# A change to a kernel

A Trainium2 kernel in raw Bass. Each change is traced through the code before it is run; then its result is given, and at the end why.

## The inputs

From the reference program:

~~~python
D_MODEL = 1024
BATCH = 1
SEQ = 1024
DEPTH = 1
DEC_BATCH = 8
DEC_SEQ = 1
PAST_LEN = 2048
PAGE_SIZE = 128
GLA_HEADS = 4
GLA_DK = D_MODEL // 2 // GLA_HEADS
GLA_DV = D_MODEL // GLA_HEADS
GLA_RANK = 16
GLA_TAU = 16.0
GLA_CHUNK = 64
ATT_GROUPS = ((128, 1), (512, 4), (2048, 16))
N_GROUPS = 3
ATT_HEADS = 4
ATT_HD = 128
ATT_BLOCK = 128
ROPE_DIM = ATT_HD // 4
ROPE_THETA = 500000.0
PEER_HEADS = 8
PEER_NKEYS = 128
PEER_NEXPERTS = PEER_NKEYS * PEER_NKEYS
PEER_DQ = 128
PEER_TOPK = 16
PEER_BLOCK = 128
NORM_EPS = 1e-6
W_QA = GLA_HEADS * GLA_DK
W_VA = GLA_HEADS * GLA_DV
W_QB = N_GROUPS * ATT_HEADS * ATT_HD
W_OB = ATT_HEADS * ATT_HD
IN_WIDTHS = (W_QA, W_QA, W_VA, W_VA, GLA_RANK, W_QB, W_QB, W_QB, D_MODEL, D_MODEL)
IN_TOTAL = 2 * W_QA + 2 * W_VA + GLA_RANK + 3 * W_QB + 2 * D_MODEL
kernel_name = 'hybrid_gla_dilated_peer_step'
_drawn_inputs = setup_inputs
def setup_inputs(seed: int = 0) -> dict:
    key = jax.random.key(seed)
    ks = jax.random.split(key, 32)
    def nrm(k, shape, scale):
        return jax.random.normal(k, shape, jnp.float32) * scale
    def kv_shape(w):
        return (DEPTH, DEC_BATCH, min(w, PAST_LEN), 2, ATT_HEADS, ATT_HD)
    return {
        'x_prompt': nrm(ks[0], (BATCH, SEQ, D_MODEL), 1.0),
        'x_sample': nrm(ks[1], (DEC_BATCH, DEC_SEQ, D_MODEL), 1.0),
        'c_prompt': nrm(ks[2], (BATCH, D_MODEL), 1.0),
        'c_sample': nrm(ks[3], (DEC_BATCH, D_MODEL), 1.0),
        'state_gla': nrm(ks[4], (DEPTH, DEC_BATCH, GLA_HEADS, GLA_DK, GLA_DV), 0.3),
        'cache_kv_w128': nrm(ks[5], kv_shape(128), 1.0),
        'cache_kv_w512': nrm(ks[6], kv_shape(512), 1.0),
        'cache_kv_w2048': nrm(ks[7], kv_shape(2048), 1.0),
        'ada_w': nrm(ks[8], (DEPTH, D_MODEL, 6 * D_MODEL), 0.5 * D_MODEL ** -0.5),
        'ada_b': nrm(ks[9], (DEPTH, 6 * D_MODEL), 0.01),
        'norm1_g': 1.0 + nrm(ks[10], (DEPTH, D_MODEL), 0.05),
        'w_in': nrm(ks[11], (DEPTH, D_MODEL, IN_TOTAL), D_MODEL ** -0.5),
        'gla_a_w2': nrm(ks[12], (DEPTH, GLA_RANK, W_QA), GLA_RANK ** -0.5),
        'gla_a_b': nrm(ks[13], (DEPTH, W_QA), 0.1),
        'gla_gn_g': 1.0 + nrm(ks[14], (DEPTH, W_VA), 0.05),
        'w_branch_a': nrm(ks[15], (DEPTH, W_VA, D_MODEL), W_VA ** -0.5),
        'w_branch_b': nrm(ks[16], (DEPTH, W_OB, D_MODEL), W_OB ** -0.5),
        'w_out': nrm(ks[17], (DEPTH, D_MODEL, D_MODEL), D_MODEL ** -0.5),
        'norm2_g': 1.0 + nrm(ks[18], (DEPTH, D_MODEL), 0.05),
        'peer_wq': nrm(ks[19], (DEPTH, D_MODEL, PEER_HEADS * PEER_DQ), D_MODEL ** -0.5),
        'peer_k1': nrm(ks[20], (DEPTH, PEER_NKEYS, PEER_DQ // 2), (PEER_DQ // 2) ** -0.5),
        'peer_k2': nrm(ks[21], (DEPTH, PEER_NKEYS, PEER_DQ // 2), (PEER_DQ // 2) ** -0.5),
        'peer_u': nrm(ks[22], (DEPTH, PEER_NEXPERTS, D_MODEL), D_MODEL ** -0.5),
        'peer_v': nrm(ks[23], (DEPTH, PEER_NEXPERTS, D_MODEL), PEER_HEADS ** -0.5),
        'final_g': 1.0 + nrm(ks[24], (D_MODEL,), 0.05),
    }
def setup_inputs(seed=0):
    import zlib
    import numpy as np
    out = dict(_drawn_inputs(seed))
    spreads = {}
    factors = {'gla_gn_g': 7.807, 'norm2_g': 4.038}
    for name, (base, spread) in spreads.items():
        noise = np.random.default_rng([zlib.crc32(name.encode()), seed]).standard_normal(out[name].shape)
        drawn = base * np.exp(spread * noise) if base else spread * noise
        out[name] = jnp.asarray(drawn.astype(out[name].dtype))
    for name, factor in factors.items():
        out[name] = (out[name] * factor).astype(out[name].dtype)
    return out
~~~

## The kernel

This version passes the check below. Parts that the changes do not touch are left out, as marked.

~~~python
from contextlib import ExitStack
import numpy as np
import concourse.bass as bass
from concourse import mybir
from concourse.alu_op_type import AluOpType as ALU
F32 = mybir.dt.float32
BF16 = mybir.dt.bfloat16
U32 = mybir.dt.uint32
ACT = mybir.ActivationFunctionType
AX = mybir.AxisListType
P = 128
D = 1024
KD = D // P
SEQ = 1024
TILES = SEQ // P
NS = 8
ROWS = SEQ + NS
# ... lines 18 to 23 left out
AH, HD = 4, 128
NG = len(GROUPS)
QH = NG * AH
ROT = HD // 4 // 2
THETA = 500000.0
PH, NK, DQ, TOPK = 8, 128, 128, 16
EPS = 1e-6
# ... lines 31 to 43 left out
def at_least(eng, sem, value):
    if not isinstance(value, int) or value > 0:
        eng.wait_ge(sem, value)
def early(eng, value):
    if not isinstance(value, int):
        eng.compute_val(value)
    return value
def first_then_loop(eng, n, body):
    body(0)
    with eng.Fori(1, n) as i:
        body(i)
def chained(eng, sem, base=0):
    count = [0]
    def link(ins):
        count[0] += 1
        ins.then_inc(sem, 1)
        eng.wait_ge(sem, base + count[0])
    link.count = count
    return link
# ... lines 63 to 84 left out
C_ID, C_CAUSAL, C_RESTART, C_PICK, C_SLOT = 0, 128, 256, 384, 512
C_W = 528
class Ctx:
    def __init__(self, nc, stack, ins, outs, consts):
# ... lines 89 to 92 left out
        self.mod = nc.dram_tensor("mod_scratch", (1 + NS, 6 * D), F32).ap()
        self.mix = nc.dram_tensor("mix_scratch", (ROWS, GH * GV + AH * HD), F32).ap()
        self.x1 = nc.dram_tensor("x1_scratch", (ROWS, D), F32).ap()
        self.h2 = nc.dram_tensor("h2_scratch", (ROWS, D), F32).ap()
    def sem(self, name, kept=False):
        handle = self.nc.alloc_semaphore(name)
        if not kept:
            self.phase_sems.append(handle)
        return handle
# ... lines 102 to 107 left out
class Phase:
# ... lines 109 to 114 left out
    def sb(self, name, shape, dt=F32):
        return self.stack.enter_context(self.k.nc.sbuf_tensor(name, shape, dt))
    def ps(self, name, shape, dt=F32):
        return self.stack.enter_context(self.k.nc.psum_tensor(name, shape, dt))
def modulation(k, misc):
    nc = k.nc
    NB, U, W = 12, 3, 512
    M = 1 + NS
# ... lines 123 to 125 left out
    prod, summed, stored = k.sem("mod_product"), k.sem("mod_summed"), k.sem("mod_stored")
    k.cachecopy = cachecopy
    with k.phase() as f:
# ... lines 129 to 131 left out
        bias, mod = f.sb("ada_bias", [M, 6 * D]), f.sb("mod_sb", [M, 6 * D])
# ... lines 133 to 137 left out
            def _(sp):
                sp.dma_start(c9[0:1, :], k.i["c_prompt"]).then_inc(c_in, 16)
                sp.dma_start(c9[1:M, :], k.i["c_sample"]).then_inc(c_in, 16)
                sp.dma_start(misc[:, :], k.c["misc"]).then_inc(c_in, 16)
                sp.dma_start(bias[:, :], k.i["ada_b"].to_broadcast([M, 6 * D])).then_inc(c_in, 16)
                def step(j):
                    for u in range(U):
                        at_least(sp, prod, j * U + u + 1 - U)
                        sp.dma_start(w[u][:, :, :], wv[:, :, bass.ds(j * (U * W) + u * W, W)]).then_inc(w_in_[u], 16)
                first_then_loop(sp, NB // U, step)
                sp.wait_ge(summed, NB)
                sp.dma_start(k.mod, mod[:, :]).then_inc(stored, 16)
                sp.wait_ge(stored, 16)
            @block.scalar
            def _(act):
                act.wait_ge(c_in, 64)
                nc.scalar.activation(e9[:, :], c9[:, :], ACT.Exp, scale=-1.0).then_inc(act_s, 1)
            @block.vector
            def _(dve):
                dve.wait_ge(act_s, 1)
                link = chained(dve, silu_s)
                link(nc.vector.tensor_scalar_add(e9[:, :], e9[:, :], 1.0))
                link(nc.vector.reciprocal(s9[:, :], e9[:, :]))
                link(nc.vector.tensor_tensor(s9[:, :], s9[:, :], c9[:, :], ALU.mult))
                dve.wait_ge(tps, 1)
                nc.vector.tensor_copy(cT[:, :, :], pT[:, :, 0:M]).then_inc(tsb, 1)
                def step(j):
                    for u in range(U):
                        dve.wait_ge(prod, j * U + u + 1)
                        cols = bass.ds(j * (U * W) + u * W, W)
                        nc.vector.tensor_tensor(mod[:, cols], pm[u][:, :], bias[:, cols], ALU.add).then_inc(summed, 1)
                first_then_loop(dve, NB // U, step)
            @block.tensor
            def _(pe):
                pe.wait_ge(silu_s, 3)
                for c in range(KD):
                    last = nc.tensor.transpose(pT[:, c, 0:M], s9[:, c * P:(c + 1) * P], misc[0:M, C_ID:C_ID + M])
                last.then_inc(tps, 1)
                pe.wait_ge(tsb, 1)
                def step(j):
                    for u in range(U):
                        pe.wait_ge(w_in_[u], 16 * j + 16)
                        at_least(pe, summed, j * U + u + 1 - U)
                        for c in range(KD):
                            last = nc.tensor.matmul(pm[u][:, :], cT[:, c, :], w[u][:, c, :], start=(c == 0), stop=(c == KD - 1))
                        last.then_inc(prod, 1)
                first_then_loop(pe, NB // U, step)
def norm_and_project(k, misc):
    nc = k.nc
    W, U = 464, 3
    STEPS = INW // W
    assert STEPS * W == INW and STEPS % U == 0
    x_in, sqs, steps, h_made, hps, hev = (k.sem("n1_" + n) for n in ("loaded", "squares", "steps", "h_made", "hT_psum", "hT_ready"))
    gm_s, root = k.sem("n1_gain_steps"), k.sem("n1_root")
    w_l = [k.sem(f"win_loaded{u}") for u in range(U)]
    prod, evac, used, zout = k.sem("z_product"), k.sem("z_evacuated"), k.sem("win_used"), [k.sem(f"z_stored{u}") for u in range(U)]
    with k.phase() as f:
# ... lines 195 to 197 left out
        with k.phase() as f1:
# ... lines 199 to 201 left out
            junk, h = f1.sb("n1_junk", [P, 2, D]), f1.sb("n1_h", [P, 2, D])
            ss, rs = f1.sb("n1_ss", [P, TILES + 1]), f1.sb("n1_rs", [P, TILES + 1])
# ... lines 204 to 206 left out
                def _(sp):
                    sp.dma_start(mods[:, 0, :, :].rearrange("p a d -> p (a d)"), k.mod[0:1, 0:2 * D].to_broadcast([P, 2 * D])).then_inc(x_in, 16)
                    sp.dma_start(mods[0:NS, 1, :, :].rearrange("p a d -> p (a d)"), k.mod[1:1 + NS, 0:2 * D]).then_inc(x_in, 16)
                    sp.dma_start(g[:, :], k.i["norm1_g"].to_broadcast([P, D])).then_inc(x_in, 16)
                    sp.dma_start(xs[:, 0:TILES, :], k.i["x_prompt"][0].rearrange("(t p) d -> p t d", p=P)).then_inc(x_in, 16)
                    sp.dma_start(xs[0:NS, TILES, :], k.i["x_sample"][:, 0, :]).then_inc(x_in, 16)
                    for u in range(U):
                        sp.dma_start(w[u][:, :, :], wv[:, :, u * W:(u + 1) * W]).then_inc(w_l[u], 16)
# ... lines 215 to 224 left out
                def _(act):
                    act.wait_ge(x_in, 80)
                    act.wait_ge(gm_s, 3)
                    for i in range(TILES + 1):
                        R = rows_of(i)
                        at_least(act, sqs, i - 1)
                        nc.scalar.activation(junk[0:R, i % 2, :], xs[0:R, i, :], ACT.Square, accum_out=ss[0:R, i:i + 1]).then_inc(sqs, 1)
                    act.wait_ge(steps, 2)
                    nc.scalar.activation(rs[:, :], ss[:, :], ACT.Sqrt).then_inc(root, 1)
                    def tile(i, b):
                        R = rows_of(i)
                        act.wait_ge(hps, i + 1)
                        nc.scalar.copy(hT[:, :, bass.ds(i * P, R)], pT[b][:, :, 0:R]).then_inc(hev, 1)
                    all_tiles(act, tile)
# ... lines 239 to 251 left out
                    def tile(i, b):
                        R = rows_of(i)
                        n = 1 if R == NS else 0
                        if not isinstance(i, int) or i > 1:
                            dve.wait_ge(hps, i - 1)
                        link = chained(dve, steps, 2 + i)
                        link(nc.vector.scalar_tensor_tensor(out=h[0:R, b, :], in0=xs[0:R, i, :] if isinstance(i, int) else xs[:, bass.ds(i, 1), :].rearrange("p a d -> p (a d)"),
                                                            scalar=rs[0:R, bass.ds(i, 1)], in1=mods[0:R, n, 1, :], op0=ALU.mult, op1=ALU.mult))
                        nc.vector.tensor_tensor(h[0:R, b, :], h[0:R, b, :], mods[0:R, n, 0, :], ALU.add).then_inc(h_made, 1)
                    all_tiles(dve, tile)
                @block.tensor
                def _(pe):
                    def tile(i, b):
                        R = rows_of(i)
                        pe.wait_ge(h_made, i + 1)
                        if not isinstance(i, int) or i > 1:
                            pe.wait_ge(hev, i - 1)
                        for c in range(KD):
                            last = nc.tensor.transpose(pT[b][:, c, 0:R], h[0:R, b, c * P:(c + 1) * P], misc[0:R, C_ID:C_ID + R])
                        last.then_inc(hps, 1)
                    all_tiles(pe, tile)
# ... lines 273 to 279 left out
            def _(sp):
                def shift_caches(n):
                    for name, (width, _) in zip(("w128", "w512", "w2048"), GROUPS):
                        src = k.i["cache_kv_" + name][0, bass.ds(n, 1), 1:width].rearrange("n w a h d -> n (w a h d)")
                        dst = k.o["kv_" + name + "_sample"][0, bass.ds(n, 1), 0:width - 1].rearrange("n w a h d -> n (w a h d)")
                        sp.dma_start(dst.rearrange("n (p f) -> n p f", p=16), src.rearrange("n (p f) -> n p f", p=16)).then_inc(k.cachecopy, 16)
                with sp.Fori(1, STEPS // U) as j:
                    for u in range(U):
                        sp.wait_ge(used, j * U + u + 1 - U)
                        sp.dma_start(w[u][:, :, :], wv[:, :, bass.ds(j * (U * W) + u * W, W)]).then_inc(w_l[u], 16)
                    shift_caches(j)
                shift_caches(0)
                for n in range(STEPS // U, NS):
                    shift_caches(n)
# ... lines 294 to 310 left out
            def _(pe):
                def step(j):
                    for u in range(U):
                        pe.wait_ge(w_l[u], 16 * j + 16)
                        for t in range(T1):
                            R = NS if t == TILES else P
                            at_least(pe, evac, j * (U * T1) + u * T1 + t + 1 - NBK)
                            for c in range(KD):
                                last = nc.tensor.matmul(pz[t % NBK][0:R, 0:W], hT[:, c, t * P:t * P + R], w[u][:, c, :],
                                                        start=(c == 0), stop=(c == KD - 1))
                            last.then_inc(prod, 1)
                        nc.tensor.wait_ge(prod, j * (U * T1) + (u + 1) * T1)
                        pe.sem_inc(used, 1)
                first_then_loop(pe, STEPS // U, step)
def prompt_mixers(k, misc):
# ... lines 326 to 336 left out
    USES = 12
    with k.phase() as f:
# ... lines 339 to 343 left out
        kT, V = f.sb("mx_kT", [P, QH, SEQ]), f.sb("mx_V", [P, TILES, QH * HD])
# ... lines 345 to 368 left out
        ident = misc[:, C_ID:C_ID + P]
# ... lines 370 to 380 left out
        with nc.Block() as block:
            @block.gpsimd
            def _(pool):
                pool.dma_start(masks[:, :], k.c["masks"]).then_inc(s["cast"], 16)
                pool.dma_start(identb[:, :], k.c["misc"][:, C_ID:C_ID + P]).then_inc(s["cast"], 16)
                nc.gpsimd.memset(S[0][:, :, :], 0.0).then_inc(s["init"], 1)
                nc.gpsimd.memset(kT[:, :, :], 0.0).then_inc(s["init"], 1)
            @block.sync
            def _(sp):
# ... lines 390 to 406 left out
                def tile(i, st1, lag1, st0, lag0, late):
                    one, rows, upds, turned = (early(sp, x) for x in (i + 1, i * P, 8 * i + 8, USES * i + 4))
# ... lines 409 to 536 left out
            def _(act):
# ... lines 538 to 562 left out
                def tile(i, st1, lag1, st0, lag0, late):
# ... lines 564 to 570 left out
                    for h in range(GH):
                        nc.scalar.activation((xa, kpp)[h // 2][:, (h % 2) * GV:(h % 2 + 1) * GV], big[:, h, 0:GV], ACT.Square,
                                             accum_out=gst[:, 0, h:h + 1]).then_inc(s["squares"], 1)
# ... lines 574 to 577 left out
                    for h in range(AH):
# ... lines 579 to 582 left out
                        nc.scalar.activation(Pm[:, :], sc_all[:, 0:NKEY], ACT.Exp, bias=nm[:, h:h + 1], scale=SCALE_B,
                                             accum_out=sm[:, h:h + 1]).then_inc(s["exp"], 1)
# ... lines 585 to 601 left out
            def _(dve):
# ... lines 603 to 626 left out
                def tile(i, st1, lag1, st0, lag0, late):
# ... lines 628 to 639 left out
                    x1, x2 = zq[:, :, 0:ROT], zq[:, :, ROT:2 * ROT]
# ... lines 641 to 704 left out
def sample_mixers(k, misc):
# ... lines 706 to 715 left out
    with k.phase() as f:
# ... lines 717 to 725 left out
        nsel = f.sb("sm_nsel", [R, NS, P])
# ... lines 727 to 735 left out
        ident = misc[:, C_ID:C_ID + P]
        eye8 = misc[:, C_PICK + NS * NS:C_PICK + 2 * NS * NS].rearrange("p (n m) -> p n m", m=NS)
# ... lines 738 to 741 left out
        with nc.Block() as block:
# ... lines 743 to 817 left out
            def _(act):
# ... lines 819 to 830 left out
                for h in range(GH):
                    nc.scalar.activation(xa_row(f, h, om), up[h // 2][0:R, (h % 2) * GV:(h % 2 + 1) * GV], ACT.Square,
                                         accum_out=st[:, 0, h:h + 1]).then_inc(s["sq"], 1)
# ... lines 834 to 840 left out
            def _(dve):
# ... lines 842 to 849 left out
                x1, x2 = qk[:, :, 0:ROT], qk[:, :, ROT:2 * ROT]
# ... lines 851 to 854 left out
                nc.vector.tensor_copy(nsel[:, :, :], ident[0:R, 0:NS].unsqueeze(2).to_broadcast([R, NS, P])).then_inc(s["nsel"], 1)
# ... lines 856 to 935 left out
class Together:
    def __init__(self, eng, sem):
        self.eng, self.sem, self.count = eng, sem, 0
    def mark(self, ins):
        self.count += 1
        ins.then_inc(self.sem, 1)
    def wait_all(self):
        self.eng.wait_ge(self.sem, self.count)
def merge_and_route(k, misc):
# ... lines 945 to 951 left out
    s = {n: k.sem("rt_" + n) for n in names}
    with k.phase() as f:
# ... lines 954 to 959 left out
        mg, h2, q2 = f.sb("rt_mg", [P, D]), f.sb("rt_h2", [P, D]), f.sb("rt_q2", [P, D])
        sc = f.sb("rt_s", [P, PH, 2, NK])
        g2n = q2
        rs = f.sb("rt_rs", [P, 2])
# ... lines 964 to 974 left out
        ident = misc[:, C_ID:C_ID + P]
# ... lines 976 to 984 left out
        with nc.Block() as block:
            @block.sync
            def _(sp):
                sp.dma_start(k12[:, 0, 0:64], k.i["peer_k1"][0]).then_inc(s["k12_l"], 16)
                sp.dma_start(k12[:, 0, 64:128], k.i["peer_k2"][0]).then_inc(s["k12_l"], 16)
                def load_m(rows, R):
                    sp.dma_start(m[0:R, :], k.mix[bass.ds(rows, R), :]).then_inc(s["m_l"], 16)
                def load_gz(rows, R):
                    sp.dma_start(gz[0:R, :], k.z[bass.ds(rows, R), GZA:INW]).then_inc(s["gz_l"], 16)
# ... lines 994 to 996 left out
                def load_w(t, name, sem):
                    sp.dma_start(t[:, :, :], k.i[name][0].rearrange("(k p) n -> p k n", p=P)).then_inc(s[sem], 16)
# ... lines 999 to 1004 left out
                sp.dma_start(mods[:, :, :].rearrange("p a d -> p (a d)"), k.mod[0:1, 2 * D:5 * D].to_broadcast([P, 3 * D])).then_inc(s["mod_l"], 16)
                sp.dma_start(g2n[:, :], k.i["norm2_g"].to_broadcast([P, D])).then_inc(s["mod_l"], 16)
                load_w(wQ, "peer_wq", "wQ")
                def tile(i, R, _):
                    if isinstance(i, int) and i == 0:
                        return
                    rows = early(sp, i * P)
                    one = early(sp, i)
                    sp.wait_ge(s["mT_ps"], one)
                    load_m(rows, R)
                    sp.wait_ge(s["merged"], one)
                    load_gz(rows, R)
                    sp.wait_ge(s["x1"], one)
                    load_x(rows, R)
                all_tiles(sp, tile)
                sp.wait_ge(s["h2"], TILES)
                sp.dma_start(mods[0:NS, :, :].rearrange("p a d -> p (a d)"), k.mod[1:1 + NS, 2 * D:5 * D]).then_inc(s["mod_l"], 16)
                sp.wait_ge(s["qT_ps"], TILES)
                sp.dma_start(g2n[0:NS, :], k.i["norm2_g"].to_broadcast([NS, D])).then_inc(s["mod_l"], 16)
            @block.tensor
            def _(pe):
                pe.wait_ge(s["k12_l"], 32)
                nc.tensor.transpose(kps[:, :], k12[:, 0, :], ident).then_inc(s["k12_ps"], 1)
                def turn(dst, src, n, R, sem):
                    for c in range(n):
                        last = nc.tensor.transpose(dst[:, c, 0:R], src[0:R, c * P:(c + 1) * P], ident[0:R, 0:R])
                    last.then_inc(s[sem], 1)
# ... lines 1032 to 1039 left out
                def tile(i, R, R_next):
# ... lines 1041 to 1054 left out
                    pe.wait_ge(s["gT"], i + 1)
                    loaded(i, "wO")
                    product(0, Tg, 0, KD, wO, R).then_inc(s["proj"], 1)
                    pe.wait_ge(s["h2"], i + 1)
# ... lines 1059 to 1073 left out
            def _(act):
                def copy_T(T, src, ps_sem, value, n, R, sem):
                    act.wait_ge(s[ps_sem], value)
                    nc.scalar.copy(T[:, 0:n, 0:R], src[:, 0:n, 0:R]).then_inc(s[sem], 1)
                def gate_exp(i, R):
                    act.wait_ge(s["gz_l"], 16 * i + 16)
                    nc.scalar.activation(gz[0:R, :], gz[0:R, :], ACT.Exp, scale=-1.0).then_inc(s["sig_e"], 1)
                def softmax_exp(i, R):
                    act.wait_ge(s["gsub"], i + 1)
                    nc.scalar.activation(cg[0:R], cg[0:R], ACT.Exp).then_inc(s["gexp"], 1)
                def tile(i, R, R_next):
                    first = isinstance(i, int) and i == 0
# ... lines 1086 to 1092 left out
                    act.wait_ge(s["x1"], i + 1)
                    act.dma_start(k.x1[bass.ds(i * P, R), :], mg[0:R, :]).then_inc(s["x1_out"], 16)
                    at_least(act, s["h2_out"], 16 * i)
                    at_least(act, s["hT_ps"], i)
                    nc.scalar.activation(h2[0:R, :], mg[0:R, :], ACT.Square, accum_out=rs[0:R, 0:1]).then_inc(s["sq"], 1)
                    act.wait_ge(s["var_steps"], 2 * i + 2)
                    nc.scalar.activation(rs[0:R, 1:2], rs[0:R, 0:1], ACT.Sqrt).then_inc(s["root"], 1)
                    act.wait_ge(s["h2"], i + 1)
                    act.dma_start(k.h2[bass.ds(i * P, R), :], h2[0:R, :]).then_inc(s["h2_out"], 16)
# ... lines 1102 to 1107 left out
                    if R == NS or first:
                        act.wait_ge(s["gain"], 1 if first else 2)
# ... lines 1110 to 1119 left out
            def _(dve):
# ... lines 1121 to 1126 left out
                steps = [None]
                def top_keys(i, R):
                    dve.wait_ge(s["s"], i + 1)
                    dve.sem_inc(s["top_start"], 1)
# ... lines 1131 to 1135 left out
                    steps[0].wait_all()
                def top16(lists):
                    for vals, _, best, _ in lists:
                        steps[0].mark(nc.vector.max(best[:, 0:8], vals))
                    steps[0].wait_all()
# ... lines 1141 to 1143 left out
                    steps[0].wait_all()
                    for _, rest, best, _ in lists:
                        steps[0].mark(nc.vector.max(best[:, 8:16], rest))
                    steps[0].wait_all()
                    for _, rest, best, place in lists:
                        steps[0].mark(nc.vector.max_index(place[:, 8:16], best[:, 8:16], rest))
                    steps[0].wait_all()
                def top_pairs(R):
# ... lines 1152 to 1154 left out
                    steps[0].wait_all()
                    top16([(cand[0:R, h].rearrange("p a b -> p (a b)"), work[0:R, h, :], cs[0:R, h, :], ci[0:R, h, :]) for h in range(PH)])
                def top_experts(i, R):
                    nc.vector.tensor_tensor(cg[0:R], cs[0:R], cs[0:R, :, 0:1].to_broadcast([R, PH, TOPK]), ALU.subtract).then_inc(s["gsub"], 1)
                    mark, wait_all = steps[0].mark, steps[0].wait_all
# ... lines 1160 to 1174 left out
                    for a in range(2):
                        mark(nc.vector.reduce_sum(cf[0:R, a].rearrange("p h n -> p (h n)").unsqueeze(2), hits[a].rearrange("p (n j) -> p n j", j=TOPK), AX.X))
                    wait_all()
                    dst = k.idx_s[0:R, :] if R == NS else k.idx[:, bass.ds(i * P, P)]
                    mark(nc.vector.scalar_tensor_tensor(out=dst, in0=cf[0:R, 0].rearrange("p h n -> p (h n)"), scalar=float(NK),
                                                        in1=cf[0:R, 1].rearrange("p h n -> p (h n)"), op0=ALU.mult, op1=ALU.add))
                    dve.wait_ge(s["gexp"], i + 1)
                    mark(nc.vector.reduce_sum(gs[0:R, 0, :].unsqueeze(2), cg[0:R], AX.X))
                    wait_all()
                    mark(nc.vector.reciprocal(gs[0:R, 1, :], gs[0:R, 0, :]))
                    wait_all()
                    dst = k.gate[:, bass.ds(i * P, P)] if R == P else k.gate_s[0:R, :]
                    nc.vector.tensor_tensor(dst.rearrange("p (h n) -> p h n", h=PH), cg[0:R],
                                            gs[0:R, 1, :].unsqueeze(2).to_broadcast([R, PH, TOPK]), ALU.mult).then_inc(s["top_done"], 1)
                def sigmoids(i, R):
                    dve.wait_ge(s["sig_e"], i + 1)
                    step = chained(dve, s["sig_steps"], 2 * i)
                    step(nc.vector.tensor_scalar_add(gz[0:R, :], gz[0:R, :], 1.0))
                    step(nc.vector.reciprocal(gz[0:R, :], gz[0:R, :]))
                def tile(i, R, R_next):
                    first = isinstance(i, int) and i == 0
                    if first:
# ... lines 1197 to 1200 left out
                    step = chained(dve, s["mg_steps"], 2 * i)
                    step(nc.vector.tensor_tensor(gz[0:R, 0:D], Gf[0:R, 2 * 512:4 * 512], gz[0:R, 0:D], ALU.mult))
                    step(nc.vector.tensor_tensor(gz[0:R, D:2 * D], Gf[0:R, 0:2 * 512], gz[0:R, D:2 * D], ALU.mult))
                    at_least(dve, s["x1_out"], 16 * i)
                    nc.vector.tensor_tensor(mg[0:R, :], gz[0:R, 0:D], gz[0:R, D:2 * D], ALU.add).then_inc(s["merged"], 1)
                    if not first:
                        top_pairs(P)
                    if R == NS or first:
                        dve.wait_ge(s["mod_l"], 32 if first else 64)
                        nc.vector.scalar_tensor_tensor(out=mods[0:R, 2, :], in0=mods[0:R, 2, :], scalar=1.0, in1=g2n[0:R, :],
                                                       op0=ALU.add, op1=ALU.mult).then_inc(s["gain"], 1)
                        dve.wait_ge(s["gain"], 1 if first else 2)
                    dve.wait_ge(s["proj"], i + 1)
                    dve.wait_ge(s["x_l"], 16 * i + 16)
                    nc.vector.tensor_tensor(mg[0:R, :], Gf[0:R, 0:D], mods[0:R, 0, :], ALU.mult).then_inc(s["x1a"], 1)
                    dve.wait_ge(s["x1a"], i + 1)
                    nc.vector.tensor_tensor(mg[0:R, :], mg[0:R, :], x[0:R, :], ALU.add).then_inc(s["x1"], 1)
                    dve.wait_ge(s["sq"], i + 1)
                    step = chained(dve, s["var_steps"], 2 * i)
                    step(nc.vector.tensor_scalar(rs[0:R, 0:1], rs[0:R, 0:1], 1.0 / D, EPS, ALU.mult, ALU.add))
                    step(nc.vector.reciprocal(rs[0:R, 0:1], rs[0:R, 0:1]))
                    dve.wait_ge(s["root"], i + 1)
                    step = chained(dve, s["h2_steps"], i)
                    step(nc.vector.scalar_tensor_tensor(out=h2[0:R, :], in0=mg[0:R, :], scalar=rs[0:R, 1:2], in1=mods[0:R, 2, :], op0=ALU.mult, op1=ALU.mult))
                    nc.vector.tensor_tensor(h2[0:R, :], h2[0:R, :], mods[0:R, 1, :], ALU.add).then_inc(s["h2"], 1)
                    if not first:
                        top_experts(i - 1, P)
                    if R_next:
                        sigmoids(i + 1, R_next)
                all_tiles(dve, tile)
                top_keys(TILES, NS)
                top_pairs(NS)
                top_experts(TILES, NS)
GELU_C = float(np.sqrt(2.0 / np.pi))
def gelu_steps(nc, link, a, t, u):
    link(nc.vector.tensor_tensor(t, a, a, ALU.mult))
    link(nc.vector.tensor_scalar(t, t, 0.044715, 1.0, ALU.mult, ALU.add))
    link(nc.vector.tensor_tensor(u, t, a, ALU.mult))
    return nc.vector.tensor_scalar(u, u, -50.0, None, ALU.max)
def experts(k, misc):
    nc = k.nc
# ... lines 1242 to 1247 stand in the diff
    us = [k.sem(f"ex_u_sample{n}") for n in range(NS)]
    vs = [k.sem(f"ex_v_sample{n}") for n in range(NS)]
    ul = [k.sem(f"ex_u_loaded{q}") for q in range(NQ)]
    vl = [k.sem(f"ex_v_loaded{q}") for q in range(NQ)]
    u_dram, v_dram = k.i["peer_u"], k.i["peer_v"]
    with k.phase() as f:
        U = [f.sb(f"ex_U{n}", [P, D]) for n in range(NSLOT)]
        V = [f.sb(f"ex_V{n}", [P, D]) for n in range(NSLOT)]
        g2m, fg = f.sb("ex_g2", [P, 2, D]), f.sb("ex_fg", [P, D])
        h2, x1, junk, y = f.sb("ex_h2", [P, D]), f.sb("ex_x1", [P, D]), f.sb("ex_junk", [P, D]), f.sb("ex_y", [P, D])
        idx = [f.sb(f"ex_idx{b}", [P, NSLOT], U32) for b in range(2)]
        idxT, gT = f.sb("ex_idxT", [P, NS], U32), f.sb("ex_gT", [P, NS])
        nsel = f.sb("ex_nsel", [NS, NS, P])
        wm = f.sb("ex_wm", [P, NS, NS])
        a, t, uu, w = (f.sb("ex_" + n, [P, NSLOT]) for n in ("a", "t", "u", "w"))
        dg = f.sb("ex_diag", [P, NSLOT, P])
        rs, sq_junk = f.sb("ex_rs", [P, 2]), f.sb("ex_sq_junk", [P, D])
        zb, zr = f.sb("ex_zero", [P, P], BF16), f.sb("ex_zero_row", [P, 512], BF16)
        acc = f.ps("ex_acc", [P, 2, 512])
        bc = [f.ps(f"ex_bc{n}", [P, 2, 512]) for n in range(2)]
        tp = f.ps("ex_tp", [P, 2 * NS])
        ident = misc[:, C_ID:C_ID + P]
# ... lines 1270 to 1275 stand in the diff
                sp.dma_start(g2m[:, 0, :], k.mod[0:1, 5 * D:6 * D].to_broadcast([P, D])).then_inc(s["mod"], 16)
                sp.dma_start(g2m[SL, 1, :], k.mod[1:1 + NS, 5 * D:6 * D]).then_inc(s["mod"], 16)
# ... lines 1278 to 1361 stand in the diff
                    pool.wait_ge(p["staged"], i * PH + h + 1)
                    for table, buf, used, loaded in ((u_dram, U, "dotted", ul), (v_dram, V, "vdone", vl)):
                        for n in range(NSLOT):
                            if n % GRP == 0:
                                pool.wait_ge(p[used], (i * PH + h) * NSLOT + n + GRP)
                                pool.sem_inc(p["zero"], 1)
                            pool.indirect_dma_start(out=buf[n][:, :], out_offset=None, in_=table,
                                                    in_offset=bass.IndirectOffsetOnAxis(ap=idx[b][:, n:n + 1], axis=0)).then_inc(loaded[n // GRP], 16)
                with pool.Fori(0, TILES) as i:
                    with pool.Fori(0, PH // 2) as pair:
                        for b in range(2):
# ... lines 1373 to 1379 stand in the diff
                    for b in range(2):
                        nc.tensor.matmul(acc[:, b, :], zb[:, :], zr[:, :], start=True, stop=False)
                    with pe.Fori(0, PH) as h:
                        for n in range(NSLOT):
                            if n % GRP == 0:
                                pe.wait_ge(vl[n // GRP], (i * PH + h) * (16 * GRP) + 16 * GRP)
                            pe.wait_ge(p["diag"], (i * PH + h) * NSLOT + n + 1)
                            for b in range(2):
                                last = nc.tensor.matmul(acc[:, b, :], dg[:, n, :], V[n][:, b * 512:(b + 1) * 512], start=False, stop=False)
                            last.then_inc(p["vdone"], 1)
                    for b in range(2):
                        last = nc.tensor.matmul(acc[:, b, :], zb[:, :], zr[:, :], start=False, stop=True)
# ... lines 1392 to 1397 stand in the diff
                    act.wait_ge(p["w"], i * PH + h + 1)
                    for n in range(NSLOT):
                        act.wait_ge(p["vdone"], (i * PH + h) * NSLOT + n + 1)
                        nc.scalar.activation(dg[:, n, :], ident, ACT.Copy, scale=w[:, n:n + 1]).then_inc(p["diag"], 1)
                def tail(i):
                    act.wait_ge(p["x2"], i + 1)
                    nc.scalar.activation(sq_junk[:, :], y[:, :], ACT.Square, accum_out=rs[:, 0:1]).then_inc(p["sq"], 1)
                    act.wait_ge(p["v_steps"], 2 * i + 2)
                    nc.scalar.activation(rs[:, 1:2], rs[:, 0:1], ACT.Sqrt).then_inc(p["root"], 1)
                    act.wait_ge(p["y"], i + 1)
                    act.dma_start(k.o["y_prompt"][0, bass.ds(i * P, P), :], y[:, :]).then_inc(p["y_out"], 16)
                def tile(i):
                    head(i, 0)
                    if not (isinstance(i, int) and i == 0):
                        tail(i - 1)
                    with act.Fori(1, PH) as h:
                        head(i, h)
                first_then_loop(act, TILES, tile)
                tail(TILES - 1)
# ... lines 1417 to 1425 stand in the diff
                        if n % GRP == 0:
                            dve.wait_ge(ul[n // GRP], (i * PH + h) * (16 * GRP) + 16 * GRP)
                        nc.vector.tensor_tensor_reduce(out=U[n][:, :], in0=U[n][:, :], in1=h2[:, :], scale=1.0, scalar=0.0, op0=ALU.mult, op1=ALU.add,
                                                       accum_out=a[:, n:n + 1]).then_inc(p["dotted"], 1)
                    dve.wait_ge(p["dotted"], (i * PH + h) * NSLOT + 2 * NSLOT)
                    dve.sem_inc(p["dots_done"], NSLOT)
                    link = chained(dve, p["g_steps"], (i * PH + h) * 6)
                    gelu_steps(nc, link, a[:, :], t[:, :], uu[:, :]).then_inc(p["g_u"], 1)
                    dve.wait_ge(p["g_exp"], i * PH + h + 1)
                    link(nc.vector.tensor_scalar_add(uu[:, :], uu[:, :], 1.0))
                    link(nc.vector.reciprocal(t[:, :], uu[:, :]))
                    link(nc.vector.tensor_tensor(t[:, :], t[:, :], a[:, :], ALU.mult))
                    gate = k.gate[:, bass.ds(i * P + h * NSLOT, NSLOT)]
                    at_least(dve, p["diag"], (i * PH + h) * NSLOT)
                    nc.vector.tensor_tensor(w[:, :], t[:, :], gate, ALU.mult).then_inc(p["w"], 1)
# ... lines 1441 to 1446 stand in the diff
                    nc.vector.tensor_tensor(y[:, :], y[:, :], x1[:, :], ALU.add).then_inc(p["x2"], 1)
                    dve.wait_ge(p["sq"], i + 1)
                    link = chained(dve, p["v_steps"], 2 * i)
                    link(nc.vector.tensor_scalar(rs[:, 0:1], rs[:, 0:1], 1.0 / D, EPS, ALU.mult, ALU.add))
                    link(nc.vector.reciprocal(rs[:, 0:1], rs[:, 0:1]))
                    dve.wait_ge(p["root"], i + 1)
                    nc.vector.scalar_tensor_tensor(out=y[:, :], in0=y[:, :], scalar=rs[:, 1:2], in1=fg[:, :], op0=ALU.mult, op1=ALU.mult).then_inc(p["y"], 1)
                def tile(i):
                    dve.wait_ge(p["h2_l"], 16 * i + 16)
                    head(i, 0)
                    if not (isinstance(i, int) and i == 0):
                        tail(i - 1)
                    with dve.Fori(1, PH) as h:
                        head(i, h)
                first_then_loop(dve, TILES, tile)
                tail(TILES - 1)
def program(nc, ins, outs):
    with ExitStack() as stack:
        k = Ctx(nc, stack, ins, outs, {n: nc.inline_tensor(a, "table_" + n).ap() for n, a in constants().items()})
        misc = stack.enter_context(nc.sbuf_tensor("misc", [P, C_W], F32))
        modulation(k, misc)
        norm_and_project(k, misc)
        k.clear_sems()
        prompt_mixers(k, misc)
        k.clear_sems()
        sample_mixers(k, misc)
        k.clear_sems()
        k.idx = stack.enter_context(nc.sbuf_tensor("expert_idx", [P, SEQ], U32))
        k.gate = stack.enter_context(nc.sbuf_tensor("expert_gate", [P, SEQ], F32))
        k.idx_s = stack.enter_context(nc.sbuf_tensor("expert_idx_sample", [NS, P], F32))
        k.gate_s = stack.enter_context(nc.sbuf_tensor("expert_gate_sample", [NS, P], F32))
        merge_and_route(k, misc)
        k.clear_sems()
        experts(k, misc)
        k.clear_sems()
        with nc.Block() as block:
            @block.sync
            def _(sp):
                sp.wait_ge(k.cachecopy, 16 * NS * NG)
# ... lines 1486 to 1488 left out
OUTS = [("y_prompt", (1, SEQ, D)), ("y_sample", (NS, 1, D)), ("state_prompt", (1, 1, GH, GK, GV)), ("state_sample", (1, NS, GH, GK, GV)),
# ... lines 1490 to 1510 left out
~~~

## The check

Each version is built for the chip and then run in the instruction-level simulator with its race detector on. The run must end, and the outputs must be finite and agree with the reference within bounds. A version can fail by a data race, a semaphore race, a deadlock, NaN or inf, wrong values, a read of memory that it has not written, or a refusal by the build. The simulator fills memory that was never written with NaN and refuses most reads of bytes that still belong to an earlier tile.

## Change 1, to the kernel above

~~~diff
--- before.py
+++ after.py
@@ -1242,6 +1242,7 @@
     NSLOT = TOPK
     GRP = 4
     NQ = NSLOT // GRP
+    HALF = NSLOT - NS
     names = ("in", "mod", "idxT_ps", "idxT", "bc", "bc_used", "dots", "s_u", "s_exp", "steps", "wm", "s_sum", "s_t", "x1", "sq", "var", "root", "y", "h2_l", "x1_l",
              "staged", "dotted", "g_steps", "g_u", "g_exp", "w", "diag", "vdone", "zero", "tail_t", "t_steps", "y_out", "h2s", "nsel", "tiles_done")
     s = {n: k.sem("ex_" + n) for n in names}
@@ -1270,6 +1271,8 @@
         eye8 = misc[:, C_PICK + NS * NS:C_PICK + 2 * NS * NS].rearrange("p (n m) -> p n m", m=NS)
         accf = acc[:, :, :].rearrange("p b n -> p (b n)")
         SL = slice(0, NS)
+        p = {n: k.sem("ep_" + n) for n in ("h2_l", "x1_l", "dotted", "g_steps", "g_u", "g_exp", "w", "diag", "vdone", "zero", "acc_t", "x2", "sq", "v_steps", "root", "y",
+                                           "y_out", "summed", "staged", "dots_done")}
         with nc.Block() as block:
             @block.sync
             def _(sp):
@@ -1278,84 +1281,27 @@
                 sp.dma_start(fg[:, :], k.i["final_g"].to_broadcast([P, D])).then_inc(s["mod"], 16)
                 sp.dma_start(h2[SL, :], k.h2[SEQ:ROWS, :]).then_inc(s["h2s"], 16)
                 sp.dma_start(x1[SL, :], k.x1[SEQ:ROWS, :]).then_inc(s["mod"], 16)
-                sp.wait_ge(s["y"], 1)
-                sp.dma_start(k.o["y_sample"][:, 0, :], y[SL, :]).then_inc(s["y_out"], 16)
-                sp.wait_ge(s["y_out"], 16)
+                def tile(i):
+                    first = isinstance(i, int) and i == 0
+                    rows, last_dot, t1 = early(sp, i * P), early(sp, i * (PH * NSLOT)), early(sp, i)
+                    if first:
+                        sp.wait_ge(s["bc"], NS)
+                    at_least(sp, p["dots_done"], last_dot)
+                    sp.dma_start(h2[:, :], k.h2[bass.ds(rows, P), :]).then_inc(p["h2_l"], 16)
+                    if first:
+                        sp.wait_ge(s["x1"], 1)
+                    at_least(sp, p["x2"], t1)
+                    sp.dma_start(x1[:, :], k.x1[bass.ds(rows, P), :]).then_inc(p["x1_l"], 16)
+                    if first:
+                        sp.wait_ge(s["y"], 1)
+                        sp.dma_start(k.o["y_sample"][:, 0, :], y[SL, :]).then_inc(s["y_out"], 16)
+                first_then_loop(sp, TILES, tile)
             @block.gpsimd
             def _(pool):
                 pool.wait_ge(s["idxT"], 1)
                 for n in range(NS):
-                    pool.indirect_dma_start(out=U[n][:, :], out_offset=None, in_=u_dram, in_offset=bass.IndirectOffsetOnAxis(ap=idxT[:, n:n + 1], axis=0)).then_inc(us[n], 16)
-                    pool.indirect_dma_start(out=V[n][:, :], out_offset=None, in_=v_dram, in_offset=bass.IndirectOffsetOnAxis(ap=idxT[:, n:n + 1], axis=0)).then_inc(vs[n], 16)
-            @block.tensor
-            def _(pe):
-                nc.tensor.transpose(tp[:, 0:NS], k.idx_s[:, :], ident[SL, SL])
-                nc.tensor.transpose(tp[:, NS:2 * NS], k.gate_s[:, :], ident[SL, SL]).then_inc(s["idxT_ps"], 1)
-                pe.wait_ge(s["h2s"], 16)
-                pe.wait_ge(s["nsel"], 1)
-                for n in range(NS):
-                    at_least(pe, s["dots"], n - 1)
-                    for b in range(2):
-                        last = nc.tensor.matmul(bc[n % 2][:, b, :], nsel[:, n, :], h2[SL, b * 512:(b + 1) * 512], start=True, stop=True)
-                    last.then_inc(s["bc"], 1)
-                pe.wait_ge(s["wm"], 1)
-                for n in range(NS):
-                    pe.wait_ge(vs[n], 16)
-                for b in range(2):
-                    for n in range(NS):
-                        last = nc.tensor.matmul(acc[SL, b, :], wm[:, n, :], V[n][:, b * 512:(b + 1) * 512], start=(n == 0), stop=(n == NS - 1))
-                last.then_inc(s["s_sum"], 1)
-            @block.scalar
-            def _(act):
-                act.wait_ge(s["s_u"], 1)
-                nc.scalar.activation(uu[:, SL], uu[:, SL], ACT.Exp, scale=-2 * GELU_C).then_inc(s["s_exp"], 1)
-                act.wait_ge(s["x1"], 1)
-                nc.scalar.activation(junk[SL, :], y[SL, :], ACT.Square, accum_out=rs[SL, 0:1]).then_inc(s["sq"], 1)
-                act.wait_ge(s["var"], 1)
-                nc.scalar.activation(rs[SL, 1:2], rs[SL, 0:1], ACT.Sqrt).then_inc(s["root"], 1)
-            @block.vector
-            def _(dve):
-                link = chained(dve, s["steps"])
-                nc.vector.tensor_copy(nsel[:, :, :], ident[SL, SL].unsqueeze(2).to_broadcast([NS, NS, P])).then_inc(s["nsel"], 1)
-                dve.wait_ge(s["idxT_ps"], 1)
-                link(nc.vector.tensor_copy(gT[:, :], tp[:, NS:2 * NS]))
-                nc.vector.tensor_copy(idxT[:, :], tp[:, 0:NS]).then_inc(s["idxT"], 1)
-                for n in range(NS):
-                    dve.wait_ge(s["bc"], n + 1)
-                    dve.wait_ge(us[n], 16)
-                    nc.vector.tensor_tensor_reduce(out=U[n][:, :], in0=U[n][:, :], in1=bc[n % 2][:, :, :].rearrange("p b n -> p (b n)"), scale=1.0, scalar=0.0,
-                                                   op0=ALU.mult, op1=ALU.add, accum_out=a[:, n:n + 1]).then_inc(s["dots"], 1)
-                dve.wait_ge(s["dots"], NS)
-                gelu_steps(nc, link, a[:, SL], t[:, SL], uu[:, SL]).then_inc(s["s_u"], 1)
-                dve.wait_ge(s["s_exp"], 1)
-                link(nc.vector.tensor_scalar_add(uu[:, SL], uu[:, SL], 1.0))
-                link(nc.vector.reciprocal(t[:, SL], uu[:, SL]))
-                link(nc.vector.tensor_tensor(t[:, SL], t[:, SL], a[:, SL], ALU.mult))
-                link(nc.vector.tensor_tensor(t[:, SL], t[:, SL], gT[:, :], ALU.mult))
-                nc.vector.tensor_tensor(wm[:, :, :], t[:, SL].unsqueeze(2).to_broadcast([P, NS, NS]), eye8, ALU.mult).then_inc(s["wm"], 1)
-                dve.wait_ge(s["mod"], 64)
-                dve.wait_ge(s["s_sum"], 1)
-                link(nc.vector.tensor_tensor(y[SL, :], accf[SL, :], g2m[SL, 1, :], ALU.mult))
-                nc.vector.tensor_tensor(y[SL, :], y[SL, :], x1[SL, :], ALU.add).then_inc(s["x1"], 1)
-                dve.wait_ge(s["sq"], 1)
-                link(nc.vector.tensor_scalar(rs[SL, 0:1], rs[SL, 0:1], 1.0 / D, EPS, ALU.mult, ALU.add))
-                nc.vector.reciprocal(rs[SL, 0:1], rs[SL, 0:1]).then_inc(s["var"], 1)
-                dve.wait_ge(s["root"], 1)
-                nc.vector.scalar_tensor_tensor(out=y[SL, :], in0=y[SL, :], scalar=rs[SL, 1:2], in1=fg[SL, :], op0=ALU.mult, op1=ALU.mult).then_inc(s["y"], 1)
-        p = {n: k.sem("ep_" + n) for n in ("h2_l", "x1_l", "dotted", "g_steps", "g_u", "g_exp", "w", "diag", "vdone", "zero", "acc_t", "x2", "sq", "v_steps", "root", "y",
-                                           "y_out", "summed", "staged", "dots_done")}
-        with nc.Block() as block:
-            @block.sync
-            def _(sp):
-                def tile(i):
-                    rows, last_dot, t1 = early(sp, i * P), early(sp, i * (PH * NSLOT)), early(sp, i)
-                    at_least(sp, p["dots_done"], last_dot)
-                    sp.dma_start(h2[:, :], k.h2[bass.ds(rows, P), :]).then_inc(p["h2_l"], 16)
-                    at_least(sp, p["x2"], t1)
-                    sp.dma_start(x1[:, :], k.x1[bass.ds(rows, P), :]).then_inc(p["x1_l"], 16)
-                first_then_loop(sp, TILES, tile)
-            @block.gpsimd
-            def _(pool):
+                    pool.indirect_dma_start(out=U[HALF + n][:, :], out_offset=None, in_=u_dram, in_offset=bass.IndirectOffsetOnAxis(ap=idxT[:, n:n + 1], axis=0)).then_inc(us[n], 16)
+                    pool.indirect_dma_start(out=V[HALF + n][:, :], out_offset=None, in_=v_dram, in_offset=bass.IndirectOffsetOnAxis(ap=idxT[:, n:n + 1], axis=0)).then_inc(vs[n], 16)
                 def head(i, pair, b):
                     h = pair * 2 + b
                     nc.gpsimd.tensor_copy(idx[b][:, :], k.idx[:, bass.ds(i * P + h * NSLOT, NSLOT)]).then_inc(p["staged"], 1)
@@ -1373,7 +1319,25 @@
                             head(i, pair, b)
             @block.tensor
             def _(pe):
-                pe.sem_inc(p["vdone"], NSLOT)
+                pe.sem_inc(p["vdone"], HALF)
+                nc.tensor.transpose(tp[:, 0:NS], k.idx_s[:, :], ident[SL, SL])
+                nc.tensor.transpose(tp[:, NS:2 * NS], k.gate_s[:, :], ident[SL, SL]).then_inc(s["idxT_ps"], 1)
+                pe.wait_ge(s["h2s"], 16)
+                pe.wait_ge(s["nsel"], 1)
+                for n in range(NS):
+                    at_least(pe, s["dots"], n - 1)
+                    for b in range(2):
+                        last = nc.tensor.matmul(bc[n % 2][:, b, :], nsel[:, n, :], h2[SL, b * 512:(b + 1) * 512], start=True, stop=True)
+                    last.then_inc(s["bc"], 1)
+                pe.wait_ge(s["wm"], 1)
+                for n in range(NS):
+                    pe.wait_ge(vs[n], 16)
+                for b in range(2):
+                    for n in range(NS):
+                        last = nc.tensor.matmul(acc[SL, b, :], wm[:, n, :], V[HALF + n][:, b * 512:(b + 1) * 512], start=(n == 0), stop=(n == NS - 1))
+                last.then_inc(s["s_sum"], 1)
+                pe.wait_ge(s["s_sum"], 1)
+                pe.sem_inc(p["vdone"], NSLOT - HALF)
                 pe.wait_ge(s["tiles_done"], 2)
                 with pe.Fori(0, TILES) as i:
                     pe.wait_ge(p["acc_t"], i + 1)
@@ -1392,6 +1356,12 @@
                     last.then_inc(p["summed"], 1)
             @block.scalar
             def _(act):
+                act.wait_ge(s["s_u"], 1)
+                nc.scalar.activation(uu[:, SL], uu[:, SL], ACT.Exp, scale=-2 * GELU_C).then_inc(s["s_exp"], 1)
+                act.wait_ge(s["x1"], 1)
+                nc.scalar.activation(junk[SL, :], y[SL, :], ACT.Square, accum_out=rs[SL, 0:1]).then_inc(s["sq"], 1)
+                act.wait_ge(s["var"], 1)
+                nc.scalar.activation(rs[SL, 1:2], rs[SL, 0:1], ACT.Sqrt).then_inc(s["root"], 1)
                 def head(i, h):
                     act.wait_ge(p["g_u"], i * PH + h + 1)
                     nc.scalar.activation(uu[:, :], uu[:, :], ACT.Exp, scale=-2 * GELU_C).then_inc(p["g_exp"], 1)
@@ -1417,9 +1387,37 @@
                 act.wait_ge(p["y_out"], 16 * TILES)
             @block.vector
             def _(dve):
+                dve.sem_inc(p["dotted"], HALF)
                 nc.vector.memset(zb[:, :], 0.0).then_inc(s["tiles_done"], 1)
                 nc.vector.memset(zr[:, :], 0.0).then_inc(s["tiles_done"], 1)
-                dve.sem_inc(p["dotted"], NSLOT)
+                link = chained(dve, s["steps"])
+                nc.vector.tensor_copy(nsel[:, :, :], ident[SL, SL].unsqueeze(2).to_broadcast([NS, NS, P])).then_inc(s["nsel"], 1)
+                dve.wait_ge(s["idxT_ps"], 1)
+                link(nc.vector.tensor_copy(gT[:, :], tp[:, NS:2 * NS]))
+                nc.vector.tensor_copy(idxT[:, :], tp[:, 0:NS]).then_inc(s["idxT"], 1)
+                for n in range(NS):
+                    dve.wait_ge(s["bc"], n + 1)
+                    dve.wait_ge(us[n], 16)
+                    nc.vector.tensor_tensor_reduce(out=U[HALF + n][:, :], in0=U[HALF + n][:, :], in1=bc[n % 2][:, :, :].rearrange("p b n -> p (b n)"), scale=1.0, scalar=0.0,
+                                                   op0=ALU.mult, op1=ALU.add, accum_out=a[:, n:n + 1]).then_inc(s["dots"], 1)
+                dve.wait_ge(s["dots"], NS)
+                dve.sem_inc(p["dotted"], NSLOT - HALF)
+                gelu_steps(nc, link, a[:, SL], t[:, SL], uu[:, SL]).then_inc(s["s_u"], 1)
+                dve.wait_ge(s["s_exp"], 1)
+                link(nc.vector.tensor_scalar_add(uu[:, SL], uu[:, SL], 1.0))
+                link(nc.vector.reciprocal(t[:, SL], uu[:, SL]))
+                link(nc.vector.tensor_tensor(t[:, SL], t[:, SL], a[:, SL], ALU.mult))
+                link(nc.vector.tensor_tensor(t[:, SL], t[:, SL], gT[:, :], ALU.mult))
+                nc.vector.tensor_tensor(wm[:, :, :], t[:, SL].unsqueeze(2).to_broadcast([P, NS, NS]), eye8, ALU.mult).then_inc(s["wm"], 1)
+                dve.wait_ge(s["mod"], 64)
+                dve.wait_ge(s["s_sum"], 1)
+                link(nc.vector.tensor_tensor(y[SL, :], accf[SL, :], g2m[SL, 1, :], ALU.mult))
+                nc.vector.tensor_tensor(y[SL, :], y[SL, :], x1[SL, :], ALU.add).then_inc(s["x1"], 1)
+                dve.wait_ge(s["sq"], 1)
+                link(nc.vector.tensor_scalar(rs[SL, 0:1], rs[SL, 0:1], 1.0 / D, EPS, ALU.mult, ALU.add))
+                nc.vector.reciprocal(rs[SL, 0:1], rs[SL, 0:1]).then_inc(s["var"], 1)
+                dve.wait_ge(s["root"], 1)
+                nc.vector.scalar_tensor_tensor(out=y[SL, :], in0=y[SL, :], scalar=rs[SL, 1:2], in1=fg[SL, :], op0=ALU.mult, op1=ALU.mult).then_inc(s["y"], 1)
                 dve.sem_inc(p["acc_t"], 1)
                 def head(i, h):
                     for n in range(NSLOT):
@@ -1441,6 +1439,8 @@
                 def tail(i):
                     dve.wait_ge(p["summed"], i + 1)
                     dve.wait_ge(p["x1_l"], 16 * i + 16)
+                    if isinstance(i, int) and i == 0:
+                        dve.wait_ge(s["y_out"], 16)
                     at_least(dve, p["y_out"], 16 * i)
                     nc.vector.tensor_tensor(y[:, :], accf, g2m[:, 0, :], ALU.mult).then_inc(p["acc_t"], 1)
                     dve.wait_ge(p["acc_t"], i + 2)
~~~

### Trace

1. The diff in order.
 - Hunk 1: adds `HALF = NSLOT - NS` = 16 - 8 = 8.
 - Hunk 2: creates the `p` semaphores earlier, under the same names.
 - Hunk 3: removes the first block's end. On sync, the sample stores and prompt loads merge; `sp.wait_ge(s["y_out"], 16)` goes, and waits on `bc`, `x1` and `y` arrive under `first`. On gpsimd, sample gathers go to `U[HALF + n]`, `V[HALF + n]`, followed directly by `head`.
 - Hunk 4: tensor credits `vdone` with 8, runs the sample matmuls, then credits 8 more.
 - Hunk 5: scalar runs the sample activations before the prompt `head`.
 - Hunk 6: vector credits `dotted` with 8, runs the sample work, and credits 8 more midway.
 - Hunk 7: `tail` gains a wait on `s["y_out"]` under `isinstance(i, int) and i == 0`.

2. U slots. Could the prompt gather overwrite a U slot still used by the sample? Pool waits `p[used], (i * PH + h) * NSLOT + n + GRP`. For i=0, h=0 the thresholds are 4, 8, 12, 16. The credit of 8 opens U[0..7], which the sample does not use. U[8..11] needs 12, which requires `dve.sem_inc(p["dotted"], NSLOT - HALF)`, issued after `dve.wait_ge(s["dots"], NS)`. All eight reduces, which read and write U[8..15], are complete by then. On the next head (h=1) the thresholds start at 20, met by prompt reduces counting up from 16. The head's own check `(i * PH + h) * NSLOT + 2 * NSLOT` is 32 for the first head: 16 credits plus 16 reduces. The counts agree.

3. V slots. The thresholds on `vdone` are the same 4, 8, 12, 16. V[8..15] is read by the sample matmuls; `last.then_inc(s["s_sum"], 1)`, `pe.wait_ge(s["s_sum"], 1)` and then the second credit come in that order. The Trainium skill's PSUM page says matmuls start and complete in program order, so the last one's increment covers the earlier ones. Scalar's wait for `vdone >= n + 1` during the first head is met by credits, and `dg` had no earlier reader. This closes.

4. Does the merge make a cycle? Pool issues 16 sample gathers after `idxT`, then stages head 0 and fills U[0..7]; it stops at 12 until the sample dots. Vector needs `us` and `bc`, which do not depend on the stopped pool work. PE needs `vs`, already issued. Sync waits `bc` 8, loads h2, waits `x1`, loads x1, waits `y`, stores. Vector reaches `h2_l` 16 only after its sample work, and that load depends only on `bc`. Every chain advances.

5. h2 and x1. The prompt h2 load writes all rows while PE reads `h2[SL]`. Sync's `sp.wait_ge(s["bc"], NS)` under `first` is emitted, since `first_then_loop` calls `body(0)` with a Python int. The x1 load waits for `s["x1"]`, which rides on the vector add reading `x1[SL]`. That add follows `mod` 64 (g2m, g2m, fg and x1 at 16 each), so the sample load has landed too. Both close.

6. a, t, uu, rs, acc. Sample `a`, `t`, `uu` uses are joined by `link`, `s_exp` and, for the `wm` product, through `s_sum`. The accumulator read for the sample `y` is waited through `link` before `dve.sem_inc(p["acc_t"], 1)`, and PE waits `acc_t` 1 before its zeroing matmuls. The `bc` buffers keep the `s["dots"] >= n - 1` guard: at n=2 it is 1, so bc[0] has been read; at n=7 it is 6, so dot 5 has finished with bc[1]. Scalar's prompt write of `rs` follows `x2`, issued by vector after the sample's `rs` reads; vector is a strict FIFO on the skill's account.

7. y. The store `sp.dma_start(k.o["y_sample"][:, 0, :], y[SL, :])` reads y rows 0..7 asynchronously and adds 16 to `s["y_out"]`. Vector's `tail` rewrites all of `y`. Is the new wait emitted for that first rewrite? `first_then_loop(dve, TILES, tile)` calls `tile(0)` with an int, where the guard `if not (isinstance(i, int) and i == 0)` skips the tail. The first tail therefore comes from `with eng.Fori(1, n) as i: body(i)`, where `tail(i - 1)` receives a register expression, not an int. The condition is false at trace time. The only int call is `tail(TILES - 1)`, that is 7, and 7 is not 0. So `dve.wait_ge(s["y_out"], 16)` is placed in the program nowhere.

8. Does another line order the store before the rewrite? At loop trip i=1 the tail waits `summed >= 1`, `x1_l >= 16` and `p["y_out"] >= 0`.
 - `summed` comes from PE, which depends on gathers, vector and scalar, never on the store.
 - `x1_l` 16 comes from a load issued before the store, and a DMA's landing says nothing about a later one; the skill's DMA page gives the completion semaphore as the ordering.
 - `p["y_out"]` is a different semaphore, used by scalar's prompt store, and its threshold is zero here.
 - `h2_l` for tile 1 (32) comes from a load that sync issues after the store, but sync never waits for the store's completion, and the same page says DMAs on one queue are not ordered in completion.
 Hence the DMA read of `y[SL, :]` and vector's `nc.vector.tensor_tensor(y[:, :], accf, g2m[:, 0, :], ALU.mult)` are unordered. In time the store probably ends long before eight heads of work, so values may well come out right; the ordering is absent all the same.

9. Remaining places. No printed line now waits for `s["y_out"]`, the old one being removed, so the later semaphore clear also lacks that completion; the clear's body is left out and is met after the y rewrite. Operands are unchanged in form: U and V gathers keep full rows, and HALF + n reaches 15, within 16 slots. No new buffer is allocated.

10. Weighing. Slots, credits, PSUM and progress close. The unemitted wait on `y` leaves a DMA read against a vector write with nothing between on every schedule, and it is met at the first prompt tail, before the end-of-phase clear. The forecast is a data race on `y` reported by the detector, with a small chance that only accesses overlapping in time are reported.

Verdict before the run: it fails with a data race (chance of passing: 6 in 100).

### Result

The version failed with a semaphore race.

~~~text
SemaphoreRace: Pool (I-7849) clears semaphore 132:ex_y_out from 16 to 0 but is not ordered after these increments of it, which may then land after it:
  SP (I-6612) (incremented it to 16)
~~~

## Trying a fix

Steps 7 and 9 found it: no wait for `s["y_out"]` is emitted. SP (I-6612) is the sample store's increment to 16; Pool (I-7849) clears 132:ex_y_out unordered. The wait must stand in the looped `tail`; ending sync with it would leave `y` exposed.

~~~diff
--- before.py
+++ after.py
@@ -1440,6 +1440,5 @@
                     dve.wait_ge(p["summed"], i + 1)
                     dve.wait_ge(p["x1_l"], 16 * i + 16)
-                    if isinstance(i, int) and i == 0:
-                        dve.wait_ge(s["y_out"], 16)
+                    dve.wait_ge(s["y_out"], 16)
                     at_least(dve, p["y_out"], 16 * i)
                     nc.vector.tensor_tensor(y[:, :], accf, g2m[:, 0, :], ALU.mult).then_inc(p["acc_t"], 1)
~~~

Every `tail` now waits for 16 before it rewrites `y`, so the store's read is ordered before the rewrite and its increment before the end of the block and the clear. The count stays 16, so later trips pass at once. The store needs only sample work that vector has already issued, so no cycle arises. The remaining risk is another semaphore or data race that the first message hid; the printed waits cover the others. Chance of passing: 91 in 100.

The patched version passed the check.

The run confirms that the emitted wait gives the clear its order; the patched version was not run on a chip. It cures the fault. The body of `clear_sems` is left out, so that the end of the block orders the clear after the wait rests on the run. "The wait must stand in the looped `tail`; ending sync with it would leave `y` exposed" is false: the tile 1 `h2` load, awaited before the rewrite, already orders the store's read. Ordering that rewrite again is more than needed.

## Why change 1 failed

The message itself gives the deciding rule: a clear must be ordered after every earlier increment of its semaphore. In the passing kernel `sp.wait_ge(s["y_out"], 16)` right after the store gave that order.

On a chip harm is unlikely (not run). By the Trainium skill's DMA page, a semaphore increment lands after every earlier write from its SDMA engine. The later `h2` load on SP uses 16 engines and vector awaits it, an order that the checker does not credit to the clear.

The trace in hindsight. Step 7 found the unbuilt wait, and step 9 saw that the clear lacks the completion, yet step 10 ranked a race on `y` first. Step 8 stopped at "the same page says DMAs on one queue are not ordered in completion" and wrongly concluded that the read and the rewrite "are unordered"; step 10 repeats this as "nothing between on every schedule".

The same passage of the DMA page says that a later descriptor's completion guarantees that an earlier one on that engine and queue has finished reading. The store only reads `y`. The tile 1 `h2` load follows it on SP and uses all 16 engines, while 8 rows use at most 8. Vector passes `dve.wait_ge(p["h2_l"], 16 * i + 16)` at 32 before the first tail rewrites `y`. Step 8 cited this load and dismissed it because SP does not wait for the store.

The wait in the patched version's `tail` is needed for the clear, not for `y`.

To carry over. When a wait moves under a trace-time `isinstance(i, int)` guard, list the int calls that reach it. Then judge the buffer and the clear separately: a later DMA on the same queue and engines, once its completion is awaited, orders the earlier one's reads, while the checker still wants the clear ordered after the earlier one's increment.
